# A change to a kernel

A Trainium2 kernel in raw Bass for eight cores. Each change is traced through the code before it is run; then its result is given, and at the end why.

## The inputs

From the reference program:

~~~python
D_MODEL = 1024
BATCH = 4
SEQ = 4096
DEPTH = 1
DEC_BATCH = 32
DEC_SEQ = 32
PAST_LEN = 2048
CHUNK = 64
Q_BLOCK = 128
PLE_DIM = 256
EPS = 1e-6
A_HEADS = D_MODEL // 128
A_DIM = 64
A_VDIM = 2 * A_DIM
R_HEADS = D_MODEL // 128
R_DK = 64
R_DV = 128
ROPE_BASE = 10000.0
D_FF = -(-8 * D_MODEL // (3 * 256)) * 256
IN_WIDTHS = (
    A_HEADS * 2 * A_DIM,
    A_HEADS * 2 * A_DIM,
    A_HEADS * A_VDIM,
    R_HEADS * R_DK,
    R_HEADS * R_DK,
    R_HEADS * R_DV,
    R_HEADS * R_DV,
    D_MODEL,
    D_MODEL,
)
IN_WIDTH = sum(IN_WIDTHS)
def setup_inputs(seed: int = 0) -> dict:
    key = jax.random.key(seed)
    ks = jax.random.split(key, 24)
    f32 = jnp.float32
    def nrm(k, shape, s):
        return jax.random.normal(k, shape, f32) * s
    def gain(k, shape):
        return 1.0 + 0.02 * jax.random.normal(k, shape, f32)
    return {
        "x_prompt": nrm(ks[0], (BATCH, SEQ, D_MODEL), 1.0),
        "x_sample": nrm(ks[1], (DEC_BATCH, DEC_SEQ, D_MODEL), 1.0),
        "cache_attn_k": nrm(ks[2], (DEPTH, DEC_BATCH, PAST_LEN, A_HEADS, 2 * A_DIM), 1.0),
        "cache_attn_v": nrm(ks[3], (DEPTH, DEC_BATCH, PAST_LEN, A_HEADS, A_VDIM), 1.0),
        "state_ret": nrm(ks[4], (DEPTH, DEC_BATCH, R_HEADS, R_DK, R_DV), 0.5),
        "p_prompt": nrm(ks[5], (DEPTH, BATCH, SEQ, PLE_DIM), 1.0),
        "p_sample": nrm(ks[6], (DEPTH, DEC_BATCH, DEC_SEQ, PLE_DIM), 1.0),
        "w_in": nrm(ks[7], (DEPTH, D_MODEL, IN_WIDTH), D_MODEL ** -0.5),
        "g_mix_norm": gain(ks[8], (DEPTH, D_MODEL)),
        "g_q_norm": gain(ks[9], (DEPTH, A_DIM)),
        "g_k_norm": gain(ks[10], (DEPTH, A_DIM)),
        "lam_q": nrm(ks[11], (DEPTH, 2, A_DIM), 0.1),
        "lam_k": nrm(ks[12], (DEPTH, 2, A_DIM), 0.1),
        "g_sub_norm": gain(ks[13], (DEPTH, A_VDIM)),
        "g_ret_norm": gain(ks[14], (DEPTH, R_HEADS, R_DV)),
        "w_o": nrm(ks[15], (DEPTH, D_MODEL, D_MODEL), D_MODEL ** -0.5),
        "g_ffn_norm": gain(ks[16], (DEPTH, D_MODEL)),
        "w_ff_gate": nrm(ks[17], (DEPTH, D_MODEL, D_FF), D_MODEL ** -0.5),
        "w_ff_up": nrm(ks[18], (DEPTH, D_MODEL, D_FF), D_MODEL ** -0.5),
        "w_ff_down": nrm(ks[19], (DEPTH, D_FF, D_MODEL), D_FF ** -0.5),
        "g_ple_norm": gain(ks[20], (DEPTH, D_MODEL)),
        "w_ple": nrm(ks[21], (DEPTH, PLE_DIM, D_MODEL), PLE_DIM ** -0.5),
        "w_ple_gate": nrm(ks[22], (DEPTH, D_MODEL, D_MODEL), D_MODEL ** -0.5),
    }
~~~

## The kernel

This version passes the check below. Parts that the changes do not touch are left out, as marked.

~~~python
import math
import numpy as np
from contextlib import ExitStack
import concourse.bass as bass
import concourse.mybir as mybir
from concourse.bass_utils import run_bass_kernel_spmd
F32 = mybir.dt.float32
BF16 = mybir.dt.bfloat16
AF = mybir.ActivationFunctionType
ALU = mybir.AluOpType
AX = mybir.AxisListType
D = 1024
NH = 8
# ... lines 14 to 18 left out
EPS = 1e-6
NOWN = 17
NOTH = 16
NLB = NOWN + NOTH
SAMP = 16
# ... lines 24 to 31 left out
def bc_rows(dram_ap_1d_tensor, offset, n, nparts=128):
    return bass.AP(dram_ap_1d_tensor, offset, [[0, nparts], [1, n]])
# ... lines 34 to 59 left out
def attention_tiles():
    tiles, n = [], 0
    halves = [(136 * h + HALF_FIRST + (HALF_STEP if h < NH - 1 else HALF_STEP_LAST) * c, h, c) for h in range(NH) for c in range(8)]
    def put_halves(upto):
        while halves and halves[0][0] <= upto:
            _, h, c = halves.pop(0)
# ... lines 66 to 70 left out
            tiles.extend(("P", h, i, g) for g in range(i + 1))
# ... lines 72 to 75 left out
def last_of_block(tile):
    kind, _, i, g = tile
# ... lines 78 to 82 left out
        if tiles[k][0] == "P":
# ... lines 84 to 89 left out
            items.append((("S",) + tiles[k], cost(k, "S")))
        if k >= AHEAD:
            items.append((("V",) + tiles[k - AHEAD], cost(k - AHEAD, "V")))
# ... lines 93 to 143 left out
HT_SLOTS = 2
# ... lines 145 to 149 left out
    for end, item in TENSOR:
        kind = item[0]
        if kind in "OXY" and item[3] < 3 or kind == "V" and not last_of_block(item[1:]):
# ... lines 153 to 189 left out
GA_RING, R_RING, Q_RING = 12, 11, 11
# ... lines 191 to 217 left out
class Need:
    def __init__(self, e):
        self.e, self.met = e, {}
    def wait_ge(self, sem, count):
        if count > self.met.get(sem.name, 0):
            self.met[sem.name] = count
            self.e.wait_ge(sem, count)
def build_program():
    nc = bass.Bass("TRN2", target_bir_lowering=False)
    def din(name, shape, dt=F32):
        return nc.dram_tensor(name, list(shape), dt, kind="ExternalInput").ap()
    def dout(name, shape, dt=F32):
        return nc.dram_tensor(name, list(shape), dt, kind="ExternalOutput").ap()
    env = dict(nc=nc)
    for name, shape in [
            ("x_own", [NOWN * 128, D]), ("x_oth", [NOTH * 128, D]), ("p_own", [NOWN * 128, PLE]), ("ckT", [4, NH, 128, PAST]),
            ("cvp", [4, NH, 128, 16 * 128]), ("sr", [NH, 64, 4 * 128]), ("w_in", [NH, 128, 8 * 1024]), ("w_o", [D, D]),
            ("w_g", [D, DFF]), ("w_u", [D, DFF]), ("w_d", [DFF, D]), ("w_ple", [PLE, D]), ("w_pg", [D, D]), ("g_mix", [1, D]),
# ... lines 236 to 242 stand in the diff
        env[name] = dout(name, shape)
    env["hT_scr"] = nc.dram_tensor("hT_scr", [NLB, 128, 8 * 128], BF16).ap()
    with ExitStack() as top:
        def sb(stack, name, shape, dt=F32):
            return stack.enter_context(nc.sbuf_tensor(name, list(shape), dt))
        def sem(name):
            return top.enter_context(nc.semaphore(name))
        env.update(sem=sem, sb=sb, psum=top.enter_context(nc.psum_tensor("psum", [128, 4096], F32)),
                   ident=sb(top, "ident", [128, 128], BF16), epsT=sb(top, "epsT", [128, 1]),
                   mixT=sb(top, "mixT", [128, NH, NOWN * 128], BF16), W=sb(top, "W", [128, 2, 8, 1024], BF16), wo_in=sem("wo_in"))
# ... lines 253 to 260 left out
def norm_phase(st, nc, sem, sb, psum, ident, epsT, x_own, x_oth, g_mix, c_ident, hT_scr, **_):
    NX, NB = 6, 3
# ... lines 263 to 277 left out
    def pT(n):
        b = 4 + n % 4
        return psum[:, b * 512:(b + 1) * 512].bitcast(BF16)
    with nc.Block() as block:
# ... lines 282 to 331 left out
        def tensor_engine(e):
            q = Need(e)
            q.wait_ge(id_cast, 1)
            for n in range(N):
# ... lines 336 to 338 left out
                for kt in range(8):
                    mm = e.transpose(out=pT(n)[:, kt * 128:(kt + 1) * 128], in_=hb[:, n % NB, kt * 128:(kt + 1) * 128],
                                     identity=ident[:, :])
                mm.then_inc(hT_filled, 1)
        def gpsimd_engine(e):
            q = Need(e)
            for n, lb in enumerate(A_ORDER):
                q.wait_ge(hs_odd if n % 2 else hs_even, n // 2 + 1)
                e.dma_start(out=hT_scr[lb], in_=hs[:, n % NB, :]).then_inc(hs_out[n % NB], 16)
# ... lines 348 to 351 left out
        block.vector(vector_engine)
# ... lines 353 to 359 stand in the diff
    cat = sb(st, "cat", [128, 2, NH])
    epsr = sb(st, "epsr", [128, 2, NH])
# ... lines 362 to 369 stand in the diff
    lex = sb(st, "lex", [128, 2])
# ... lines 371 to 373 left out
    KT = sb(st, "KT", [128, 2, NLB, 128], BF16)
    V = sb(st, "V", [128, 2, NLB, 130], BF16)
    QT = sb(st, "QTz", [128, Q_RING + 1, 2, 128], BF16)
# ... lines 377 to 383 stand in the diff
    ss = sb(st, "ss", [128, 6])
    lns = sb(st, "lns", [128, 6])
    rs = sb(st, "rs", [128, 6])
    knb = sb(st, "knb", [128, 2, 3, 128], BF16)
# ... lines 388 to 401 stand in the diff
    sg = sb(st, "sg", [128, 4, 128])
    GA = sb(st, "GA", [128, GA_RING + 1, 128])
    R = sb(st, "R", [128, R_RING + 1, 128])
    orb = sb(st, "orb", [128, 2, 128])
    ssr, lnr = [sb(st, n, [128, 2]) for n in ("ssr", "lnr")]
    rsr = sb(st, "rsr", [128, R_RING + 1])
    PT = sb(st, "PT", [128, 4, 512], BF16)
    oa = sb(st, "oa", [128, 258])
    oas = sb(st, "oas", [128, 258])
    l2r, lr = [sb(st, n, [128, 1]) for n in ("l2r", "lr")]
    el, ssu, lnu, rsu = [sb(st, n, [128, MERGE_RING]) for n in ("el", "ssu", "lnu", "rsu")]
# ... lines 413 to 416 left out
    def sems(*names):
        return [sem("B_" + n) for n in names]
    def slots(name, n):
# ... lines 420 to 426 stand in the diff
    proj_filled, proj_drained, x_filled, x_drained, S_done, AT_done = sems("proj_filled", "proj_drained", "x_filled", "x_drained", "S", "AT")
    s_filled, exp_done, pv_done, oa_drained = sems("s_filled", "exp", "pv", "oa_drained")
    lns_done, Lg_done, Ls_done, Sg_done, lnr_done, lnu_done = sems("lns", "Lg", "Ls", "Sg", "lnr", "lnu")
    sq_done, ss_done, rs_done, kn_done, knb_done, rt1_done, rt2_done, rot_done, kf_done, vr_done = sems(
        "sq", "ss", "rs", "kn", "knb", "rt1", "rt2", "rot", "kf", "vr")
    R_done = sem("B_R")
    sa_done, ga_done, sg_done, Sf_done, Sbf_done, ssr_done, rsr_done = sems(
        "sa", "ga", "sg", "Sf", "Sbf", "ssr", "rsr")
    l2r_done, lr_done, el_done, u_done, ssu_done, rsu_done, An_done, mixb_done = sems(
        "l2r", "lr", "el", "u", "ssu", "rsu", "An", "mixb")
# ... lines 437 to 443 stand in the diff
        return SHARED[(kind,) + divmod(u, NOWN)]
# ... lines 445 to 451 left out
    with nc.Block() as block:
        def sync_engine(e):
            q = Need(e)
            def fetch_hT(u):
# ... lines 456 to 459 left out
                e.dma_start(out=hT[:, u % HT_SLOTS, 0:n, :, :], in_=hT_scr[2 * t:2 * t + n].rearrange("b p (k c) -> p b k c", k=8)).then_inc(
                    ht_in[u % HT_SLOTS], 16)
# ... lines 462 to 473 stand in the diff
                if 1 <= u < NSTEP - HT_SLOTS + 1:
                    fetch_hT(u + HT_SLOTS - 1)
                if t == 3 and h:
                    q.wait_ge(x_drained, SHARED["MS", h - 1])
                    e.dma_start(out=ret_s[h - 1], in_=s0h[:, :, :].rearrange("d s e -> d (s e)")).then_inc(ret_s_out, 16)
                    q.wait_ge(Sf_done, 2 * h)
                    e.dma_start(out=ret_p[h - 1], in_=Sf[:, 1, :]).then_inc(ret_p_out, 16)
                if t == 3:
                    q.wait_ge(ret_s_out, 16 * h)
                    e.dma_start(out=s0h[:, :, :], in_=sr[h].rearrange("d (s e) -> d s e", s=4)).then_inc(s0_in, 16)
                q.wait_ge(kf_done, u + 1)
                e.dma_start(out=k_own[tok, h * 128:(h + 1) * 128], in_=kf[:, u % 2, :]).then_inc(k_out[u % 2], 16)
                q.wait_ge(proj_drained, fill_no("Y", h, t) + 1)
                e.dma_start(out=v_own[tok, h * 128:(h + 1) * 128], in_=zy[:, u % 2, 0:128]).then_inc(v_out[u % 2], 16)
# ... lines 488 to 496 left out
        def tensor_engine(e):
            q = Need(e)
            def project(kind, h, t, p):
# ... lines 500 to 505 left out
                for kt in (2 * p, 2 * p + 1):
                    mm = e.matmul(bank(b, 0, w), lhsT=hT[:, u % HT_SLOTS, 1 if kind == "O" else 0, kt, :], rhs=W[:, h % 2, kt, c0:c0 + w],
                                  start=(kt == 0), stop=(kt == 7))
                if p == 3:
                    mm.then_inc(proj_filled, 1)
            def hold_shared(item):
                q.wait_ge(x_drained, SHARED[item] - 1)
            def turn(h, t):
                u = 17 * h + t
                hold_shared(("T", h, t))
                q.wait_ge(knb_done, u + 1)
                for j in range(3 if t < SAMP else 2):
# ... lines 518 to 524 stand in the diff
                hold_shared(("R", h, t))
                if u < NSTEP:
# ... lines 527 to 536 stand in the diff
                    q.wait_ge(AT_done, v)
                    q.wait_ge(Sbf_done, v + 1)
                    if v % NOWN < SAMP:
# ... lines 540 to 556 stand in the diff
                b = SCORE_BANKS[n % len(SCORE_BANKS)]
                u = 17 * h + (i if kind == "P" else SAMP)
                q.wait_ge(exp_done, n - len(SCORE_BANKS) + 1)
                q.wait_ge(x_drained, shared("T", u))
# ... lines 561 to 568 stand in the diff
                else:
                    s = 32 * (i // 2)
                    queries = QT[:, slot(u, Q_RING), :, s:s + 32]
                    if g == 0:
                        q.wait_ge(kc_in[i % 2], 16 * (4 * h + i // 2 + 1))
                        for k in range(8):
# ... lines 575 to 582 stand in the diff
                end = ("E", h, i) if kind == "P" else ("E", h, SAMP, i)
                ob = sums_bank(end)
# ... lines 585 to 588 left out
                q.wait_ge(exp_done, n + 1)
                if kind == "P":
                    for k in range(2):
                        for m in range(2):
                            mm = e.matmul(bank(ob, m * 129, (m + 1) * 129), lhsT=PT[:, n % 4, k * 256 + m * 128:k * 256 + (m + 1) * 128],
# ... lines 594 to 613 stand in the diff
                hold_shared(("TM", blocks))
                for k, block_ in enumerate(blocks):
# ... lines 616 to 621 stand in the diff
                    project(*item)
                elif kind == "T":
# ... lines 624 to 628 left out
                elif kind == "S":
                    scores(*item[1:])
                elif kind == "V":
# ... lines 632 to 634 left out
        def scalar_engine(e):
# ... lines 636 to 638 left out
            def evict(kind, h, t):
# ... lines 640 to 647 left out
                if kind == "O":
                    e.activation(out=z[:, u % 2, ZO:ZO + 448], in_=bank(b, 0, 448), func=AF.Copy).then_inc(proj_drained, 1)
                elif kind == "X":
                    e.activation(out=z[:, u % 2, 0:512], in_=bank(b), func=AF.Copy)
                    e.activation(out=Eg[:, u % 2, 0:128], in_=bank(b, 0, 128), func=AF.Exp, scale=-1.0).then_inc(proj_drained, 1)
                else:
                    q.wait_ge(v_out[u % 2], 16 * (u // 2))
                    e.activation(out=zy[:, u % 2, :], in_=bank(b, 0, 256), func=AF.Copy)
                    e.activation(out=Eg[:, u % 2, 128:384], in_=bank(b, 256, 512), func=AF.Exp, scale=-1.0).then_inc(proj_drained, 1)
            def weights(kind, h, i, g):
                n = TILE[kind, h, i, g]
                w = tile_size(kind, g)
# ... lines 660 to 668 stand in the diff
                q.wait_ge(rs_done, u)
                q.wait_ge(kn_done, u)
                e.activation(out=lns[:, 0:n], in_=ss[:, 0:n], func=AF.Ln, scale=1.0 / 64, bias=epsT[:, :]).then_inc(lns_done, 1)
                q.wait_ge(lns_done, u + 1)
                e.activation(out=rs[:, 0:n], in_=lns[:, 0:n], func=AF.Exp, scale=-0.5).then_inc(rs_done, 1)
            def gate_logs(h, t):
# ... lines 675 to 677 left out
                e.activation(out=Eg[:, u % 2, :], in_=Eg[:, u % 2, :], func=AF.Ln, bias=one[:, :]).then_inc(Lg_done, 1)
            def gate_values(h, t):
                u = 17 * h + t
                q.wait_ge(Ls_done, u + 1)
                e.activation(out=Eg[:, u % 2, 128:384], in_=Eg[:, u % 2, 128:384], func=AF.Exp, scale=-1.0).then_inc(Sg_done, 1)
# ... lines 683 to 699 left out
            for item in ORDER:
# ... lines 701 to 712 left out
                    block_scale(*item[1:])
                elif kind == "S":
# ... lines 715 to 721 stand in the diff
            e.memset(one[:, :], 1.0)
            e.tensor_scalar(out=gsubs[:, :], in0=gsubs[:, :], scalar1=1.0 - LAM_INIT, scalar2=None, op0=ALU.mult).then_inc(gains_done, 1)
# ... lines 724 to 726 left out
            e.tensor_scalar(out=neglam[:, :], in0=ldif[:, :], scalar1=-LAM_INIT, scalar2=None, op0=ALU.add).then_inc(lam_done, 1)
            q.wait_ge(pads_set, 1)
            e.tensor_copy(out=V[:, 0, 1, 128:129], in_=ov[:, :])
            e.tensor_copy(out=V[:, 1, 1, 128:129], in_=ov[:, :]).then_inc(ov_set, 1)
            q.wait_ge(gains_done, 1)
            q.wait_ge(lam_done, 1)
            def heads_of(u, n, c0, w):
                return bass.AP(z, (u % 2) * 960 + c0, [[1920, 128], [192, n], [1, w]])
            def norms(h, t):
# ... lines 736 to 739 left out
                e.tensor_tensor(out=kn[:, 0:n, :], in0=src, in1=src, op=ALU.mult).then_inc(sq_done, 1)
                q.wait_ge(sq_done, u + 1)
                q.wait_ge(lns_done, u)
                e.tensor_reduce(out=ss[:, 0:2 * n], in_=kn[:, 0:n, :].rearrange("p j (c d) -> p (j c) d", c=2), axis=AX.X, op=ALU.add).then_inc(ss_done, 1)
            def normalise(h, t):
# ... lines 745 to 747 left out
                e.tensor_tensor(out=kn[:, 0:n, :].rearrange("p j (c d) -> p j c d", c=2),
                                in0=bass.AP(z, (u % 2) * 960 + ZQ, [[1920, 128], [192, n], [64, 2], [1, 64]]),
                                in1=bass.AP(rs, 0, [[6, 128], [2, n], [1, 2], [0, 64]]), op=ALU.mult).then_inc(kn_done, 1)
# ... lines 751 to 758 stand in the diff
                                in0=bass.AP(z, (u % 2) * 960 + ZQ + 128, [[1920, 128], [192, n], [32, 2], [1, 32]]),
# ... lines 760 to 770 stand in the diff
                q.wait_ge(sg_done, u - 1)
                e.tensor_tensor(out=sa[:, u % 2, :], in0=Eg[:, u % 2, 256:384], in1=z[:, u % 2, ZG:ZG + 128], op=ALU.mult).then_inc(sa_done, 1)
            def evict_turn(h, t):
                u = 17 * h + t
                q.wait_ge(x_filled, SHARED["T", h, t])
                if t < SAMP:
                    e.tensor_copy(out=KT[:, h % 2, 2 * t:2 * t + 2, :], in_=pT[:, 128:384].rearrange("p (b c) -> p b c", b=2))
                else:
# ... lines 779 to 800 stand in the diff
                k = 1 if t == SAMP else 0
                e.scalar_tensor_tensor(out=AT[:, u % 2, :], in0=pAT, scalar=cat[:, k, h:h + 1], in1=tri[:, k, :], op0=ALU.mult,
                                       op1=ALU.mult).then_inc(AT_done if u else x_drained, 1)
            def evict_retention(v):
                q.wait_ge(x_filled, shared("R", v + 1))
                q.wait_ge(R_done, v - 1)
                e.tensor_copy(out=orb[:, v % 2, :], in_=pOR).then_inc(x_drained, 1)
            def retention_norm(v):
                q.wait_ge(x_drained, shared("R", v + 1))
                q.wait_ge(lnr_done, v - 1)
                q.wait_ge(ssr_done, v)
                e.scalar_tensor_tensor(out=junk[:, 0, :], in0=orb[:, v % 2, :], scalar=1.0, in1=orb[:, v % 2, :], op0=ALU.mult, op1=ALU.mult,
                                       accum_out=ssr[:, v % 2:v % 2 + 1]).then_inc(ssr_done, 1)
            def advance_streams(h):
# ... lines 815 to 821 stand in the diff
                q.wait_ge(pv_done, TILE[tile] + 1)
                b = sums_bank(item)
                if i == SAMP:
                    o = oas[:, :]
                    rows = slice(32 * (m // 2), 32 * (m // 2) + 32)
                    if m % 2 == 0:
                        e.tensor_copy(out=oas[rows, :], in_=psum[rows, b * 512:b * 512 + 258]).then_inc(oa_drained, 1)
                    else:
                        q.wait_ge(oa_drained, BLOCK_END["E", h, i, m - 1])
                        e.tensor_tensor(out=oas[rows, :], in0=psum[rows, b * 512:b * 512 + 258], in1=oas[rows, :], op=ALU.add).then_inc(
# ... lines 832 to 872 left out
            def evict_mix(blocks):
                q.wait_ge(x_filled, SHARED["TM", blocks])
                for k, (h, i) in enumerate(blocks):
                    mm = e.tensor_copy(out=mixT[:, h, i * 128:(i + 1) * 128], in_=pT[:, k * 128:(k + 1) * 128])
# ... lines 877 to 904 left out
        def gpsimd_engine(e):
# ... lines 906 to 911 left out
            def load_cache(n):
# ... lines 913 to 917 left out
                e.dma_start(out=Vc[:, half, :, 0:128],
                            in_=cvp[m, h, :, half * 1024:half * 1024 + 1024].rearrange("p (b d) -> p b d", b=8)).then_inc(vc_in[half], 16)
            def swing(h, t):
                u, n = 17 * h + t, 3 if t < SAMP else 2
                q.wait_ge(proj_drained, fill_no("X", h, t) + 1)
                q.wait_ge(rot_done, u - 1)
                e.tensor_tensor(out=rt2[:, u % 2, 0:n, :].rearrange("p j (a b) -> p j a b", a=2),
                                in0=bass.AP(z, (u % 2) * 960 + ZQ + 160, [[1920, 128], [192, n], [-32, 2], [1, 32]]),
                                in1=bass.AP(sinT, t * 192, [[NOWN * 192, 128], [64, n], [32, 2], [1, 32]]), op=ALU.mult).then_inc(rt2_done, 1)
            def key_out(h, t):
# ... lines 928 to 934 stand in the diff
                q.wait_ge(proj_drained, fill_no("Y", h, t) + 1)
                if h >= 2 and t in (0, SAMP):
                    q.wait_ge(pv_done, last_tile["P" if t == 0 else "C", h - 2] + 1)
                if u >= 4:
                    q.wait_ge(x_filled, shared("R", u - 3))
                own = 2 if t == SAMP else 0
                if t < SAMP:
                    e.tensor_copy(out=V[:, h % 2, 2 * t + 1, 0:128], in_=z[:, u % 2, ZOV:ZOV + 128])
                    e.tensor_scalar(out=vrp[:, u % 4, 1, :], in0=z[:, u % 2, ZOV + 128:ZOV + 256], scalar1=dec[:, 1, h:h + 1], scalar2=0.0,
                                    op0=ALU.mult, op1=ALU.add)
# ... lines 945 to 957 left out
            def branch_gate(h, t):
# ... lines 959 to 962 left out
                e.tensor_tensor(out=GA[:, slot(u, GA_RING), :], in0=Eg[:, u % 2, 128:256], in1=gsubs[:, :], op=ALU.mult).then_inc(ga_done, 1)
            def swish(h, t):
                u = 17 * h + t
                q.wait_ge(sa_done, u + 1)
                e.tensor_tensor(out=sg[:, u % 4, :], in0=sa[:, u % 2, :], in1=grns[:, h * 128:(h + 1) * 128], op=ALU.mult).then_inc(sg_done, 1)
            def gate_retention(v):
                q.wait_ge(x_drained, shared("R", v + 1))
# ... lines 970 to 972 left out
                e.tensor_tensor(out=R[:, slot(v, R_RING), :], in0=orb[:, v % 2, :], in1=sg[:, v % 4, :], op=ALU.mult).then_inc(R_done, 1)
            def state_copy(h, t):
                u = 17 * h + t
                if t == SAMP:
# ... lines 977 to 993 stand in the diff
                kind = item[0]
                if kind == "SW":
                    swing(*item[1:])
# ... lines 997 to 1060 left out
    for _ in range(11):
# ... lines 1062 to 1076 left out
    end = {item: at for at, item in TENSOR_C}
    for at, item in TENSOR_C:
        kind, b = item[0], item[-1]
# ... lines 1080 to 1111 left out
def output_phase(st, nc, sem, sb, psum, ident, epsT, mixT, W, wo_in, x_own, p_own, w_g, w_u, w_d, w_ple, w_pg, g_ffn, g_ple,
# ... lines 1113 to 1159 left out
    with nc.Block() as block:
# ... lines 1161 to 1216 left out
        def tensor_engine(e):
            q = Need(e)
            def out_project(b):
# ... lines 1220 to 1222 left out
                for n in range(2):
                    for hh in range(8):
                        mm = e.matmul(banks("P", k, n * 512, (n + 1) * 512), lhsT=mixT[:, hh, b * 128:(b + 1) * 128],
                                      rhs=Wo[:, hh, n * 512:(n + 1) * 512], start=(hh == 0), stop=(hh == 7))
                mm.then_inc(filled["P"][k % 2], 1)
            def turn(s, b):
# ... lines 1229 to 1231 left out
                for kt in range(8):
                    mm = e.transpose(out=banks("U", k).bitcast(BF16)[:, kt * 128:(kt + 1) * 128],
                                     in_=hb[:, (NOWN * s + b) % 2, kt * 128:(kt + 1) * 128], identity=ident[:, :])
                mm.then_inc(filled["U"][k % 2], 1)
            def gate_up(f, c):
# ... lines 1237 to 1239 left out
                for w, w_in_, ring in ((Wg, wg_in, "G"), (Wu, wu_in, "U")):
# ... lines 1241 to 1243 left out
                    for kt in range(8):
                        mm = e.matmul(banks(ring, k, 0, c1 - c0), lhsT=w[:, slab % 2, kt, (f % 2) * 128:(f % 2 + 1) * 128],
                                      rhs=hT2[:, kt, c0:c1], start=(kt == 0), stop=(kt == 7))
                    mm.then_inc(filled[ring][k % 2], 1)
            def down(g, b):
# ... lines 1249 to 1255 left out
                for n in range(2):
                    for fl in range(w):
                        mm = e.matmul(banks("P", k, n * 512, (n + 1) * 512), lhsT=actT[:, g % 2, fl, b * 128:(b + 1) * 128],
                                      rhs=Wd[:, g % 2, fl, n * 512:(n + 1) * 512], start=(fl == 0), stop=(fl == w - 1))
                mm.then_inc(filled["P"][k % 2], 1)
            def turn_ple(b):
# ... lines 1262 to 1264 left out
                for k2 in range(2):
                    mm = e.transpose(out=banks("U", k).bitcast(BF16)[:, k2 * 128:(k2 + 1) * 128],
                                     in_=pb[:, b % 2, k2 * 128:(k2 + 1) * 128], identity=ident[:, :])
                mm.then_inc(filled["U"][k % 2], 1)
            def ple_gate(b):
# ... lines 1270 to 1273 left out
                for n in range(2):
                    for kt in range(8):
                        mm = e.matmul(banks("P", k, n * 512, (n + 1) * 512), lhsT=hT2[:, kt, b * 128:(b + 1) * 128],
# ... lines 1277 to 1280 left out
                for n, ring in enumerate(("G", "G2")):
                    k = FILL_C[ring, "PG", b]
                    hold(q, "G", k)
                    for k2 in range(2):
                        mm = e.matmul(banks("G", k), lhsT=plT[:, b % 2, k2, :], rhs=Wple[:, k2, n * 512:(n + 1) * 512],
# ... lines 1286 to 1357 left out
                e.tensor_tensor(out=x1[:, b, :], in0=banks("P", k), in1=xt[:, b % 2, :], op=ALU.add).then_inc(drained["P"][k % 2], 1)
# ... lines 1359 to 1377 left out
                e.tensor_tensor(out=x1[:, b, :], in0=banks("P", k), in1=x1[:, b, :], op=ALU.add).then_inc(drained["P"][k % 2], 1)
# ... lines 1379 to 1384 left out
                    e.tensor_tensor(out=xt[:, b % 2, half], in0=banks("G", k), in1=xt[:, b % 2, half], op=ALU.mult).then_inc(
                        drained["G"][k % 2], 1)
# ... lines 1387 to 1404 left out
def _consts(p):
# ... lines 1406 to 1421 left out
    c["c_sin"] = np.ascontiguousarray(np.stack([-sin, sin], axis=-2).transpose(2, 0, 1, 3, 4))
    log_g = np.log1p(-np.exp2(-5.0 - np.arange(NH, dtype=np.float64)))
    kscale = 64 ** -0.5
    j = r.astype(np.float64)[:, None]
    dec = [np.exp(log_g * (255.0 - j)) * kscale, np.exp(log_g * (127.0 - j)) * kscale, np.exp(log_g * (31.0 - j % 32)) * kscale]
    dec += [np.where(r[:, None] // 32 == s, dec[2], 0.0) for s in range(4)]
    c["c_dec"] = np.stack(dec, axis=1).astype(f32)
    cat = np.stack([np.exp(-256.0 * log_g), np.exp(-32.0 * log_g)])
    c["c_cat"] = np.ascontiguousarray(np.broadcast_to(cat, (128, 2, NH))).astype(f32)
    epsr = [EPS * np.exp(-2.0 * log_g * (j + 1.0)), EPS * np.exp(-2.0 * log_g * (j % 32 + 1.0))]
    c["c_epsr"] = np.stack(epsr, axis=1).astype(f32)
    tri = (r[:, None] <= r[None, :])
    same = (r[:, None] // 32 == r[None, :] // 32)
    c["c_tri"] = np.stack([tri, tri & same], axis=1).astype(f32)
# ... lines 1436 to 1442 stand in the diff
    for h in range(NH):
        cols = [w[:, 5120 + h * 128: 5120 + (h + 1) * 128],
# ... lines 1445 to 1452 left out
        segs.append(np.concatenate(cols, axis=1).reshape(8, 128, 1024).transpose(1, 0, 2).reshape(128, 8 * 1024))
    return np.ascontiguousarray(np.stack(segs, axis=0))
def make_in_maps(inputs):
# ... lines 1456 to 1475 left out
    for c in range(8):
        b, p = c // 2, c % 2
        own = list(range(p, 32, 2))
# ... lines 1479 to 1490 left out
def assemble(results):
# ... lines 1492 to 1499 left out
    for c in range(8):
        b, p = c // 2, c % 2
        own = list(range(p, 32, 2))
# ... lines 1503 to 1522 left out
~~~

## The check

Each version is built for the chip and then run in the instruction-level simulator with its race detector on. The run must end, and the outputs must be finite and agree with the reference within bounds. A version can fail by a data race, a semaphore race, a deadlock, NaN or inf, wrong values, a read of memory that it has not written, or a refusal by the build. The simulator fills memory that was never written with NaN and refuses most reads of bytes that still belong to an earlier tile.

## Change 1, to the kernel above

~~~diff
--- before.py
+++ after.py
@@ -236,7 +236,7 @@
             ("g_ffn", [1, D]), ("g_ple", [1, D]), ("g_q", [1, 64]), ("g_k", [1, 64]), ("g_sub", [1, 128]), ("g_rn", [1, NH * 128]),
             ("lam_q", [1, 128]), ("lam_k", [1, 128]), ("c_ident", [128, 128]), ("c_cos", [128, NOWN, 3, 32]),
             ("c_sin", [128, NOWN, 3, 2, 32]), ("c_dec", [128, 7, NH]), ("c_cat", [128, 2, NH]), ("c_epsr", [128, 2, NH]),
-            ("c_tri", [128, 2, 128]), ("c_chn", [64, 4, NH]), ("c_ov", [128, 1]), ("c_mrow", [1, 256])]:
+            ("c_tri", [128, 2, 128]), ("c_chn", [64, 4, NH]), ("c_ov", [128, 1]), ("c_mrow", [128, 256]), ("c_smask", [128, 4])]:
         env[name] = din(name, shape)
     for name, shape in [("y_own", [NOWN * 128, D]), ("k_own", [NOWN * 128, D]), ("v_own", [NOWN * 128, D]),
                         ("ret_p", [NH, 64, 128]), ("ret_s", [NH, 64, 4 * 128])]:
@@ -353,7 +353,7 @@
         block.tensor(tensor_engine)
         block.gpsimd(gpsimd_engine)
 def attention_phase(st, nc, sem, sb, psum, ident, epsT, mixT, W, wo_in, w_o, ckT, cvp, sr, w_in, g_q, g_k, g_sub, g_rn, lam_q, lam_k, c_cos,
-                    c_sin, c_dec, c_cat, c_epsr, c_tri, c_chn, c_ov, c_mrow, k_own, v_own, ret_p, ret_s, hT_scr, **_):
+                    c_sin, c_dec, c_cat, c_epsr, c_tri, c_chn, c_ov, c_mrow, c_smask, k_own, v_own, ret_p, ret_s, hT_scr, **_):
     cosT = sb(st, "cosT", [128, NOWN, 3, 32])
     sinT = sb(st, "sinT", [128, NOWN, 3, 2, 32])
     dec = sb(st, "dec", [128, 7, NH])
@@ -362,8 +362,9 @@
     tri = sb(st, "tri", [128, 2, 128])
     chn = sb(st, "chn", [64, 4, NH])
     ov = sb(st, "ov", [128, 1])
-    mrow = sb(st, "mrow", [1, 256], BF16)
-    G = sb(st, "G", [128, 6, 64])
+    mrow = sb(st, "mrow", [128, 256], BF16)
+    smask = sb(st, "smask", [128, 4])
+    G = sb(st, "G", [128, 3, 64])
     gsubs = sb(st, "gsubs", [128, 128])
     grns = sb(st, "grns", [128, NH * 128])
     lred = sb(st, "lred", [128, 2])
@@ -377,7 +378,7 @@
     KcT = sb(st, "KcT", [128, 2, PAST // 2], BF16)
     Vc = sb(st, "Vc", [128, 2, 8, 130], BF16)
     s0h = sb(st, "s0h", [64, 4, 128])
-    s0b = sb(st, "s0b", [64, 4, 128], BF16)
+    s0b = sb(st, "s0b", [128, 4, 128], BF16)
     z = sb(st, "z", [128, 2, 960])
     zy = sb(st, "zy", [128, 2, 256])
     kn = sb(st, "kn", [128, 3, 128])
@@ -388,14 +389,14 @@
     kf = sb(st, "kf", [128, 2, 128])
     rt1 = sb(st, "rt1", [128, 3, 64])
     rt2 = sb(st, "rt2", [128, 2, 3, 64])
-    rot = sb(st, "rot", [128, 4, 3, 64], BF16)
+    rot = sb(st, "rot", [128, 4, 256], BF16)
     vrp = sb(st, "vrp", [128, 4, 2, 128], BF16)
     vrs = sb(st, "vrs", [128, 4, 128], BF16)
-    trT = sb(st, "trT", [64, 3, 2, 128], BF16)
+    trT = sb(st, "trT", [128, 3, 2, 128], BF16)
     AT = sb(st, "AT", [128, 2, 128], BF16)
     S = sb(st, "S", [64, 128])
     Sf = sb(st, "Sf", [64, 2, 128])
-    Sbf = sb(st, "Sbf", [64, 2, 128], BF16)
+    Sbf = sb(st, "Sbf", [128, 2, 128], BF16)
     Eg = sb(st, "Eg", [128, 2, 384])
     one = sb(st, "one", [128, 1])
     sa = sb(st, "sa", [128, 2, 128])
@@ -420,7 +421,7 @@
         return [sem("B_%s%d" % (name, k)) for k in range(n)]
     consts_in, lprod_done, lred_done, lex_done, ldif_done, lam_done, gains_done, pads_set, ov_set = sems(
         "consts_in", "lprod", "lred", "lex", "ldif", "lam", "gains", "pads_set", "ov_set")
-    mrow_in = sem("B_mrow_in")
+    mrow_in, rot_set = sem("B_mrow_in"), sem("B_rot_set")
     w_got, kc_in, vc_in, k_out, v_out = [slots(n, 2) for n in ("w_in", "kc_in", "vc_in", "k_out", "v_out")]
     ht_in = slots("ht_in", HT_SLOTS)
     s0_in, ret_s_out, ret_p_out = sems("s0_in", "ret_s_out", "ret_p_out")
@@ -437,7 +438,11 @@
     def bank(b, c0=0, c1=512):
         return psum[:, b * 512 + c0:b * 512 + c1]
     pT = bank(4).bitcast(BF16)
-    pM, pAT, pOR, pMF, pMS = bank(4, 0, 128)[0:64, :], bank(4, 128, 256), bank(4, 256, 384), bank(4, 384, 512)[0:64, :], bank(4)[0:64, :]
+    pM, pAT, pOR, pMF, pMS = bank(4, 0, 128), bank(4, 128, 256), bank(4, 256, 384), bank(4, 384, 512), bank(4)
+    def rotated(u, j):
+        return rot[:, u % 4, 64 * j:64 * j + 128]
+    def spread(n, c):
+        return bass.AP(PT, n % 4 * 512 + c, [[2048, 128], [0, 4], [1, 32]])
     merged = [item[1:] for item in ORDER if item[0] == "EN"]
     MERGE = {b: n for n, b in enumerate(merged)}
     def shared(kind, u):
@@ -462,12 +467,12 @@
             for u in range(HT_SLOTS):
                 fetch_hT(u)
             for dst, src in [(cosT[:, :, :, :], c_cos), (sinT[:, :, :, :, :], c_sin), (dec[:, :, :], c_dec), (cat[:, :, :], c_cat),
-                             (epsr[:, :, :], c_epsr), (tri[:, :, :], c_tri), (chn[:, :, :], c_chn), (ov[:, :], c_ov),
+                             (epsr[:, :, :], c_epsr), (tri[:, :, :], c_tri), (chn[:, :, :], c_chn), (ov[:, :], c_ov), (smask[:, :], c_smask),
                              (gsubs[:, :], bc_rows(g_sub.tensor, 0, 128)), (grns[:, :], bc_rows(g_rn.tensor, 0, NH * 128)),
                              (kf[:, 0, :], bc_rows(lam_q.tensor, 0, 128)), (kf[:, 1, :], bc_rows(lam_k.tensor, 0, 128))]:
                 e.dma_start(out=dst, in_=src).then_inc(consts_in, 16)
-            for j in range(6):
-                e.dma_start(out=G[:, j, :], in_=bc_rows((g_q if j < 2 else g_k).tensor, 0, 64)).then_inc(consts_in, 16)
+            for j in range(3):
+                e.dma_start(out=G[:, j, :], in_=bc_rows((g_k if j else g_q).tensor, 0, 64)).then_inc(consts_in, 16)
             for u in range(NSTEP):
                 h, t = divmod(u, NOWN)
                 tok = slice(t * 128, (t + 1) * 128)
@@ -518,7 +523,7 @@
                     e.transpose(out=pT[:, j * 128:(j + 1) * 128], in_=knb[:, u % 2, j, :], identity=ident[:, :])
                 q.wait_ge(rot_done, u + 1)
                 for j in range(2):
-                    mm = e.transpose(out=pT[0:64, (3 + j) * 128:(4 + j) * 128], in_=rot[:, u % 4, j, :], identity=ident[:, :])
+                    mm = e.transpose(out=pT[:, (3 + j) * 128:(4 + j) * 128], in_=rotated(u, j), identity=ident[:, :])
                 mm.then_inc(x_filled, 1)
             def retention(h, t):
                 u = 17 * h + t
@@ -527,10 +532,10 @@
                     q.wait_ge(vr_done, u + 1)
                     if t < SAMP:
                         if t:
-                            e.matmul(pM, lhsT=rot[:, (u - 1) % 4, 1, :], rhs=vrp[:, (u - 1) % 4, 0, :], start=True, stop=False)
-                        e.matmul(pM, lhsT=rot[:, u % 4, 2, :], rhs=vrp[:, u % 4, 1, :], start=(t == 0), stop=True)
+                            e.matmul(pM, lhsT=rotated(u - 1, 1), rhs=vrp[:, (u - 1) % 4, 0, :], start=True, stop=False)
+                        e.matmul(pM, lhsT=rotated(u, 2), rhs=vrp[:, u % 4, 1, :], start=(t == 0), stop=True)
                     else:
-                        e.matmul(pMF, lhsT=rot[:, (u - 1) % 4, 1, :], rhs=vrp[:, (u - 1) % 4, 0, :], start=True, stop=True)
+                        e.matmul(pMF, lhsT=rotated(u - 1, 1), rhs=vrp[:, (u - 1) % 4, 0, :], start=True, stop=True)
                     mm = e.matmul(pAT, lhsT=trT[:, u % 3, 1, :], rhs=trT[:, u % 3, 0, :], start=True, stop=True)
                 if u:
                     v = u - 1
@@ -540,17 +545,16 @@
                         e.matmul(pOR, lhsT=AT[:, v % 2, :], rhs=vrp[:, v % 4, 0, :], start=True, stop=False)
                         mm = e.matmul(pOR, lhsT=trT[:, v % 3, 0, :], rhs=Sbf[:, v % 2, :], start=False, stop=True)
                     else:
+                        e.matmul(pOR, lhsT=AT[:, v % 2, :], rhs=vrp[:, v % 4, 0, :], start=True, stop=False, skip_group_check=True)
                         for s in range(4):
                             own = slice(32 * s, 32 * s + 32)
-                            e.matmul(pOR[own, :], lhsT=AT[:, v % 2, own], rhs=vrp[:, v % 4, 0, :], start=True, stop=False,
-                                     tile_position=(0, 32 * s))
-                            mm = e.matmul(pOR[own, :], lhsT=trT[:, v % 3, 0, own], rhs=s0b[:, s, :], start=False, stop=True,
-                                          tile_position=(0, 32 * s))
+                            mm = e.matmul(pOR[own, :], lhsT=trT[:, v % 3, 0, own], rhs=s0b[:, s, :], start=False, stop=(s == 3),
+                                          skip_group_check=True, tile_position=(0, 32 * s))
                 mm.then_inc(x_filled, 1)
             def stream_states(h):
                 u = 17 * h + SAMP
                 hold_shared(("MS", h))
-                e.matmul(pMS, lhsT=rot[:, u % 4, 1, :], rhs=vrs[:, :, :].rearrange("p s c -> p (s c)"), start=True, stop=True).then_inc(
+                e.matmul(pMS, lhsT=rotated(u, 1), rhs=vrs[:, :, :].rearrange("p s c -> p (s c)"), start=True, stop=True).then_inc(
                     x_filled, 1)
             def scores(kind, h, i, g):
                 n = TILE[kind, h, i, g]
@@ -561,8 +565,8 @@
                 if kind == "P":
                     queries = QT[:, slot(u, Q_RING), :, :].rearrange("p m q -> p (m q)")
                     if g == i:
-                        e.matmul(bank(b, 0, 256).rearrange("p (m q) -> p m q", m=2)[:, :, 0:64], lhsT=mrow[0:1, 0:128],
-                                 rhs=mrow[0:1, 128:256].rearrange("p (m q) -> p m q", m=2), start=True, stop=False, skip_group_check=True)
+                        e.matmul(bank(b, 0, 256).rearrange("p (m q) -> p m q", m=2)[:, :, 0:64], lhsT=mrow[:, 0:128],
+                                 rhs=mrow[:, 128:256].rearrange("p (m q) -> p m q", m=2), start=True, stop=False, skip_group_check=True)
                     for k in range(2):
                         mm = e.matmul(bank(b, k * 256, (k + 1) * 256), lhsT=KT[:, h % 2, 2 * g + k, :], rhs=queries,
                                       start=(k == 1 or g < i), stop=True, skip_group_check=True)
@@ -575,8 +579,7 @@
                             mm = e.matmul(bank(b, k * 64, (k + 1) * 64), lhsT=KcT[:, i % 2, k * 128:(k + 1) * 128], rhs=queries,
                                           start=True, stop=True)
                     else:
-                        mm = e.matmul(psum[s:s + 32, b * 512:b * 512 + 64], lhsT=KT[:, h % 2, 32, s:s + 32], rhs=queries, start=True,
-                                      stop=True, tile_position=(0, s))
+                        mm = e.matmul(bank(b, 0, 64), lhsT=KT[:, h % 2, 32, :], rhs=queries, start=True, stop=True)
                 mm.then_inc(s_filled, 1)
             def weigh(kind, h, i, g):
                 n = TILE[kind, h, i, g]
@@ -594,20 +597,13 @@
                                           rhs=V[:, h % 2, 2 * g + k, 0:129], start=(g == 0 and k == 0 and m == 0),
                                           stop=(g == i and k == 1 and m == 1), skip_group_check=True)
                 else:
-                    s = 32 * (i // 2)
-                    rows = slice(s, s + 32)
                     q.wait_ge(vc_in[i % 2], 16 * (4 * h + i // 2 + 1))
                     for k in range(8 if g == 0 else 1):
                         for m in range(2):
-                            c = k * 64 + m * 32
-                            out = psum[rows, ob * 512 + m * 129:ob * 512 + (m + 1) * 129]
-                            if g == 0:
-                                mm = e.matmul(out, lhsT=PT[:, n % 4, c:c + 32], rhs=Vc[:, i % 2, k, 0:129],
-                                              start=(k == 0 and m == 0), stop=(i % 2 == 0 and k == 7 and m == 1), skip_group_check=True,
-                                              tile_position=(0, s))
-                            else:
-                                mm = e.matmul(out, lhsT=PT[rows, n % 4, c:c + 32], rhs=V[rows, h % 2, 32, 0:129], start=False,
-                                              stop=(m == 1), skip_group_check=True, tile_position=(s, s))
+                            mm = e.matmul(bank(ob, m * 129, (m + 1) * 129), lhsT=spread(n, k * 64 + m * 32),
+                                          rhs=Vc[:, i % 2, k, 0:129] if g == 0 else V[:, h % 2, 32, 0:129],
+                                          start=(g == 0 and k == 0 and m == 0), stop=(g == i % 2 and k == 7 * (1 - g) and m == 1),
+                                          skip_group_check=True)
                 mm.then_inc(pv_done, 1)
             def turn_mix(blocks):
                 q.wait_ge(mixb_done, MERGE[blocks[-1]] + 1)
@@ -616,6 +612,7 @@
                     mm = e.transpose(out=pT[:, k * 128:(k + 1) * 128], in_=mixb[:, MERGE[block_] % MERGE_RING, :], identity=ident[:, :])
                 mm.then_inc(x_filled, 1)
             q.wait_ge(mrow_in, 16)
+            q.wait_ge(pads_set, 1)
             for item in TENSOR:
                 kind = item[0]
                 if kind in ("O", "X", "Y"):
@@ -660,9 +657,12 @@
                 b = SCORE_BANKS[n % len(SCORE_BANKS)]
                 q.wait_ge(s_filled, n + 1)
                 q.wait_ge(pv_done, n - 3)
-                rows = slice(0, 128) if w == 512 else slice(32 * (i // 2), 32 * (i // 2) + 32)
-                e.activation(out=PT[rows, n % 4, 0:w], in_=psum[rows, b * 512:b * 512 + w], func=AF.Exp,
-                             scale=0.125).then_inc(exp_done, 1)
+                if w == 512:
+                    e.activation(out=PT[:, n % 4, 0:w], in_=bank(b, 0, w), func=AF.Exp, scale=0.125).then_inc(exp_done, 1)
+                else:
+                    q.wait_ge(consts_in, 16 * 16)
+                    e.activation(out=PT[:, n % 4, 0:w], in_=bank(b, 0, w), func=AF.Exp, scale=0.125,
+                                 bias=smask[:, i // 2:i // 2 + 1]).then_inc(exp_done, 1)
             def key_scales(h, t):
                 u, n = 17 * h + t, 6 if t < SAMP else 4
                 q.wait_ge(ss_done, u + 1)
@@ -715,7 +715,7 @@
                     weights(*item[1:])
         def vector_engine(e):
             q = Need(e)
-            q.wait_ge(consts_in, 16 * 18)
+            q.wait_ge(consts_in, 16 * 16)
             e.tensor_tensor(out=An[:, :], in0=kf[:, 0, :], in1=kf[:, 1, :], op=ALU.mult).then_inc(lprod_done, 1)
             q.wait_ge(lprod_done, 1)
             e.tensor_reduce(out=lred[:, :], in_=An[:, :].rearrange("p (c d) -> p c d", c=2), axis=AX.X, op=ALU.add).then_inc(lred_done, 1)
@@ -751,8 +751,9 @@
                 q.wait_ge(kn_done, u + 1)
                 if u >= 2:
                     q.wait_ge(x_filled, shared("T", u - 2))
-                e.tensor_tensor(out=knb[:, u % 2, 0:n, :], in0=kn[:, 0:n, :],
-                                in1=G[:, 0:2 * n, :].rearrange("p (j c) d -> p j (c d)", c=2), op=ALU.mult).then_inc(knb_done, 1)
+                e.tensor_tensor(out=knb[:, u % 2, 0:n, :].rearrange("p j (c d) -> p j c d", c=2),
+                                in0=kn[:, 0:n, :].rearrange("p j (c d) -> p j c d", c=2),
+                                in1=bass.AP(G, 0, [[192, 128], [64, n], [0, 2], [1, 64]]), op=ALU.mult).then_inc(knb_done, 1)
             def rotate(h, t):
                 u, n = 17 * h + t, 3 if t < SAMP else 2
                 e.tensor_tensor(out=rt1[:, 0:n, :].rearrange("p j (a b) -> p j a b", a=2),
@@ -760,11 +761,12 @@
                                 in1=bass.AP(cosT, t * 96, [[NOWN * 96, 128], [32, n], [0, 2], [1, 32]]), op=ALU.mult).then_inc(rt1_done, 1)
                 q.wait_ge(rt1_done, u + 1)
                 q.wait_ge(rt2_done, u + 1)
+                q.wait_ge(rot_set, 1)
                 if u >= 4:
                     q.wait_ge(x_filled, shared("R", u - 3))
                     if (u - 4) % NOWN == SAMP:
                         q.wait_ge(x_filled, SHARED["MS", (u - 4) // NOWN])
-                e.tensor_tensor(out=rot[:, u % 4, 0:n, :], in0=rt1[:, 0:n, :], in1=rt2[:, u % 2, 0:n, :], op=ALU.add).then_inc(rot_done, 1)
+                e.tensor_tensor(out=rot[:, u % 4, 0:64 * n].rearrange("p (j d) -> p j d", d=64), in0=rt1[:, 0:n, :], in1=rt2[:, u % 2, 0:n, :], op=ALU.add).then_inc(rot_done, 1)
             def gates(h, t):
                 u = 17 * h + t
                 q.wait_ge(Sg_done, u + 1)
@@ -779,22 +781,22 @@
                     e.tensor_copy(out=KT[:, h % 2, 32, :], in_=pT[:, 128:256])
                 for m in range(2):
                     e.tensor_copy(out=QT[64 * m:64 * m + 64, slot(u, Q_RING), m, :], in_=pT[64 * m:64 * m + 64, 0:128])
-                e.tensor_copy(out=trT[:, u % 3, :, :], in_=pT[0:64, 384:640].rearrange("p (j c) -> p j c", j=2)).then_inc(x_drained, 1)
+                e.tensor_copy(out=trT[0:64, u % 3, :, :], in_=pT[0:64, 384:640].rearrange("p (j c) -> p j c", j=2)).then_inc(x_drained, 1)
             def advance_state(h, t):
                 u = 17 * h + t
                 q.wait_ge(x_filled, SHARED["R", h, t])
                 if t == 0:
                     q.wait_ge(Sf_done, 2 * h)
                     q.wait_ge(Sbf_done, u)
-                    e.tensor_copy(out=S[:, :], in_=pM).then_inc(S_done, 1)
+                    e.tensor_copy(out=S[:, :], in_=pM[0:64, :]).then_inc(S_done, 1)
                 elif t < SAMP:
                     q.wait_ge(S_done, u)
                     q.wait_ge(Sbf_done, u)
-                    e.scalar_tensor_tensor(out=S[:, :], in0=S[:, :], scalar=chn[:, 0, h:h + 1], in1=pM, op0=ALU.mult,
+                    e.scalar_tensor_tensor(out=S[:, :], in0=S[:, :], scalar=chn[:, 0, h:h + 1], in1=pM[0:64, :], op0=ALU.mult,
                                            op1=ALU.add).then_inc(S_done, 1)
                 else:
                     q.wait_ge(ret_p_out, 16 * h)
-                    e.tensor_scalar(out=Sf[:, 0, :], in0=pMF, scalar1=chn[:, 2, h:h + 1], scalar2=None, op0=ALU.mult).then_inc(S_done, 1)
+                    e.tensor_scalar(out=Sf[:, 0, :], in0=pMF[0:64, :], scalar1=chn[:, 2, h:h + 1], scalar2=None, op0=ALU.mult).then_inc(S_done, 1)
                     q.wait_ge(S_done, u + 1)
                     e.scalar_tensor_tensor(out=Sf[:, 1, :], in0=S[:, :], scalar=chn[:, 1, h:h + 1], in1=Sf[:, 0, :], op0=ALU.mult,
                                            op1=ALU.add).then_inc(Sf_done, 2)
@@ -815,7 +817,7 @@
                 q.wait_ge(x_filled, SHARED["MS", h])
                 q.wait_ge(Sbf_done, 17 * h + 17)
                 e.scalar_tensor_tensor(out=s0h[:, :, :], in0=s0h[:, :, :], scalar=chn[:, 3, h:h + 1],
-                                       in1=pMS.rearrange("d (s c) -> d s c", s=4), op0=ALU.mult, op1=ALU.add).then_inc(x_drained, 1)
+                                       in1=pMS[0:64, :].rearrange("d (s c) -> d s c", s=4), op0=ALU.mult, op1=ALU.add).then_inc(x_drained, 1)
             def block_end(h, i, m=0):
                 item = ("E", h, i, m) if i == SAMP else ("E", h, i)
                 tile = ("P", h, i, i) if i < SAMP else ("C", h, m, m % 2)
@@ -928,7 +930,7 @@
                 u = 17 * h + t
                 q.wait_ge(kn_done, u + 1)
                 q.wait_ge(k_out[u % 2], 16 * (u // 2))
-                e.tensor_tensor(out=kf[:, u % 2, :], in0=kn[:, 1, :], in1=G[:, 2:4, :].rearrange("p c d -> p (c d)"),
+                e.tensor_tensor(out=kf[:, u % 2, :], in0=kn[:, 1, :], in1=G[:, 1:3, :].rearrange("p c d -> p (c d)"),
                                 op=ALU.mult).then_inc(kf_done, 1)
             def values(h, t):
                 u = 17 * h + t
@@ -977,17 +979,21 @@
                     q.wait_ge(s0_in, 16 * (h + 1))
                     if h:
                         q.wait_ge(x_filled, shared("R", 17 * h))
-                    e.tensor_copy(out=s0b[:, :, :], in_=s0h[:, :, :]).then_inc(Sbf_done, 1)
+                    e.tensor_copy(out=s0b[0:64, :, :], in_=s0h[:, :, :]).then_inc(Sbf_done, 1)
                     return
                 q.wait_ge(S_done, u + 1)
                 if u >= 2:
                     q.wait_ge(x_filled, shared("R", u - 1))
-                e.tensor_copy(out=Sbf[:, u % 2, :], in_=S[:, :]).then_inc(Sbf_done, 1)
+                e.tensor_copy(out=Sbf[0:64, u % 2, :], in_=S[:, :]).then_inc(Sbf_done, 1)
             e.dma_start(out=mrow[:, :], in_=c_mrow).then_inc(mrow_in, 16)
             for k in range(0, 8, 2):
                 load_weights(0, k)
             e.memset(V[:, :, :, 128:130], 1.0)
             e.memset(Vc[:, :, :, 128:130], 1.0)
+            e.memset(rot[:, :, :], 0.0).then_inc(rot_set, 1)
+            e.memset(trT[64:128, :, :, :], 0.0)
+            e.memset(Sbf[64:128, :, :], 0.0)
+            e.memset(s0b[64:128, :, :], 0.0)
             e.memset(QT[:, :, :, :], 0.0).then_inc(pads_set, 1)
             q.wait_ge(gains_done, 1)
             for item in ORDER:
@@ -1436,7 +1442,8 @@
     chn = np.stack([np.exp(256.0 * log_g), np.exp(128.0 * log_g), np.exp(-128.0 * log_g), np.exp(32.0 * log_g)])
     c["c_chn"] = np.ascontiguousarray(np.broadcast_to(chn, (64, 4, NH))).astype(f32)
     c["c_ov"] = np.full((128, 1), 1.0 if p == 1 else 0.0, dtype=f32)
-    c["c_mrow"] = np.concatenate([np.where(r >= 64, -30000.0, 0.0), np.ones(128)]).reshape(1, 256).astype(f32)
+    c["c_mrow"] = np.concatenate([np.outer(r == 0, np.where(r >= 64, -30000.0, 0.0)), np.outer(r == 0, np.ones(128))], axis=1).astype(f32)
+    c["c_smask"] = np.where(r[:, None] // 32 == np.arange(4), 0.0, -30000.0).astype(f32)
     return c
 def _perm_w_in(w):
     segs = []
~~~

### Trace

**Step 1, the hunks in order.**
- Inputs: `c_mrow` becomes [128, 256]; `c_smask` [128, 4] is new.
- The signature of `attention_phase` gains `c_smask`.
- `mrow` has 128 partitions, `smask` is new, `G` shrinks from 6 to 3 rows.
- `s0b`, `trT`, `Sbf` grow from 64 to 128 partitions; `rot` becomes [128, 4, 256].
- A semaphore `rot_set` is added.
- `pM`, `pMF`, `pMS` lose their `[0:64, :]`; `rotated` and `spread` are new.
- Sync queue: one more constant DMA, three fewer for `G`.
- TensorE: 128-wide rotary transposes, 128-row state products, decode retention, mask product, own-token scores, decode weighing, and a wait on `pads_set`.
- ScalarE: the 64-wide exp takes a bias and a wait on `consts_in`.
- VectorE: constant count 16, `knb` with a broadcast `G`, `rotate` with a `rot_set` wait, evictions restricted to rows 0:64.
- GpSimd: `G[:, 1:3, :]`, copies into rows 0:64, four memsets.
- Host: two constants.

**Step 2, constant count.** The list holds cos, sin, dec, cat, epsr, tri, chn, ov, smask, gsubs, grns and two `kf` rows: 13. `for j in range(3)` adds 3. The total is 16, and both waits ask `16 * 16`, the full sum, so no partial count can satisfy them. Lines 636 to 638 and 906 to 911 are left out; no other printed line waits on `consts_in`.

**Step 3, `G`.** `(g_k if j else g_q)` gives row 0 = q, rows 1 and 2 = k. The pattern `[[192, 128], [64, n], [0, 2], [1, 64]]` reads row j twice: j=0 q, j=1 and j=2 k, ending at element 191. With n=2 it stops at row 1. `G[:, 1:3, :]` is g_k twice, 128 wide. The pattern `[[192, 128], [64, n], [0, 2], [1, 64]]` has three free dims, as the `rs` pattern in `normalise` also has; both are VectorE reads of SBUF.

**Step 4, `mrow`.** The host array is nonzero only in row 0, so 128-deep contraction gives the outer product of the old one-row form. Every partition is filled by the casting DMA on the GpSimd queue, where casts are allowed, and `q.wait_ge(mrow_in, 16)` precedes use.

**Step 5, does `rotated` read unwritten bytes?** j=0 covers columns 0:128, j=1 64:192, j=2 128:256, all inside 256. `rotate` writes 0:192 for t<16 and 0:128 at t=16. Columns 192:256 come only from the memset. TensorE waits `pads_set`, raised by the QT memset issued after the rot memset. Is that completion enough? Each Q7 core takes its queue in order and an instruction completes when all eight cores are done, as the GPSIMD page of the Trainium skill says, so completion of QT covers the memsets ahead of it. At u=16, slot 0, columns 128:192 hold u=12's values: finite and stale. They reach only output rows 64:128.

**Step 6, who reads rows 64:128?** `pT[0:64, 384:640]`, `pM[0:64, :]`, `pMF[0:64, :]` and `pMS[0:64, :]` cut them off. No junk enters SBUF.

**Step 7, rot ordering.** VectorE writes after `rot_set`, so the memset does not race it. Slot reuse: u=4 waits `shared("R", 1)`, the retention that reads `rotated(0, 1)`; u=20 also waits MS of head 0. The wider reads sit in the same instructions, so those counts still cover them.

**Step 8, zero halves.** `trT[64:128]`, `Sbf[64:128]` and `s0b[64:128]` are memset before `pads_set`. Later writers touch 0:64 only. The pAT and pOR products over 128 rows therefore add 0·0. `lhsT` and `rhs` both have 128 partitions in each call, `vrp` products included.

**Step 9, decode retention.** One product writes pOR for all 128 rows with `start=True`; each of the former four took 32 columns of the same AT with the same `vrp`, so it equals the former four. Its start clears the bits of bank 4, where pM/pAT/pMF also live. Could an open group lose its sum? In that call pM (start, then stop) and pAT are already finished, and clearing bits leaves data. The four column tiles then use start=False at (0, 0), (0, 32), (0, 64), (0, 96), each adding where the full product set bits. They share one row tile, and the last, s=3, carries `x_filled`.

**Step 10, wider writes to bank 4.** pM now touches rows 64:128 of columns 0:128. Could an earlier reader be caught? `hold_shared` waits `x_drained` up to the previous shared item before each use, whatever the rows.

**Step 11, own-token scores.** For i=3, s=32: queries are 2×32 columns; keys are all 128 of `KT[:, h%2, 32, :]`, written in full by `evict_turn` at t=16. The output is [128, 64]. The exp computes `0.125*x + smask[:, 1]`: rows 32:64 get bias 0, the rest -30000, giving 0. Bias follows scale, as the ScalarE page of the Trainium skill states. The pointer is fp32 [128, 1], its data guarded by `consts_in`. All 128 rows of PT are now written, with `pv_done, n - 3` protecting the slot.

**Step 12, `spread`.** The PT row is 4·512 = 2048 elements, matching the first step. At n%4=3, c=7·64+32=480, the last element is 1536+511=2047. Columns p take query p mod 32, so every quadrant holds the same sums; `block_end` reads rows 32·(m//2) onwards, the right copy. Is a step of 0 legal on the stationary operand? The column step is within the range given for fast weight load, and later dims are free element steps in the SBUF page; no page forbids it, though the Trainium skill shows no such load either. This is residual risk.

**Step 13, groups in the sums bank.** i=0: start at k=0, m=0; stop at g=0, k=7, m=1. i=7: start at g=0, and stop needs g=1, k=0, m=1. Columns 129:258 rely on bits cleared by the first start, now over all four quadrants, matching the rows written. For g=1, `V[:, h%2, 32, 0:129]` is finite in all rows (column 128 from the ones memset), and PT is 0 outside the sequence.

**Step 14, does writing all quadrants collide with a drain?** Formerly i wrote only one quadrant. If the hold in lines 585 to 588 let block m+1 start in the same bank while m drained, it would now race. Those lines are left out. `sums_bank` also serves prompt blocks that write all 128 rows; the hold itself cannot be read.

**Step 15, deadlock by `pads_set`.** GpSimd reaches the memsets after DMA issues only, as far as printed; VectorE already waited for it. No printed line makes them depend on TensorE.

**Step 16, space.** rot +512 bytes, smask +16, G -768 per partition; the other tensors already reserved their bytes on all partitions.

**Step 17, weighing.** No printed line yields a fault. The riskiest new access is the step-0 `spread` with its full-bank writes; its rows are closed by `psum[rows, b * 512:b * 512 + 258]`, and its PT data by `q.wait_ge(exp_done, n + 1)`. The forecast is a pass, with the unseen bank hold and the builder's view of the repeated stationary columns as the remaining doubt.

Verdict before the run: it passes the check (chance of passing: 83 in 100).

### Result

The version was refused by the build.

~~~text
AssertionError: matmul: the stationary operand (lhsT) lowers to [[2048, 128], [0, 4], [1, 32]], which must be a [K, M] pattern with exactly one free dimension (got 3 dims including the partition dim); slice or rearrange lhsT so its free dims merge (the compiler back end: "RHS AP can only have one free dimension")
  line 256, in build_program: attention_phase(st, **env)
  line 1031, in attention_phase: block.tensor(tensor_engine)
  line 629, in tensor_engine: weigh(*item[1:])
  line 603, in weigh: mm = e.matmul(bank(ob, m * 129, (m + 1) * 129), lhsT=spread(n, k * 64 + m * 32),
~~~

## Trying a fix

The message refuses the stationary operand made by `spread(n, k * 64 + m * 32)`. It lowers to `[[2048, 128], [0, 4], [1, 32]]`: 128 partitions and two free dims, where `lhsT` may have one. The zero step keeps the two from merging, since one step cannot repeat 32 columns four times. Step 12 weighed the zero step, not the number of dims. The change set this off by replacing the slice `c:c + 32`. A repair needs a one-dim `lhsT`. Materialising the copies would make 512 PT columns 2048, so the 32-column slice is the smaller cure, with output in the sequence's own quadrant, the only one `block_end` reads. The masked 128-row contraction of the own tokens stays. The other new `lhsT` operands, `rotated`, `mrow[:, 0:128]`, `KT[:, h % 2, 32, :]` and, in decode retention, `AT[:, v % 2, :]`, have one free dim.

~~~diff
--- before.py
+++ after.py
@@ -442,6 +442,4 @@
     def rotated(u, j):
         return rot[:, u % 4, 64 * j:64 * j + 128]
-    def spread(n, c):
-        return bass.AP(PT, n % 4 * 512 + c, [[2048, 128], [0, 4], [1, 32]])
     merged = [item[1:] for item in ORDER if item[0] == "EN"]
     MERGE = {b: n for n, b in enumerate(merged)}
@@ -598,11 +596,13 @@
                                           stop=(g == i and k == 1 and m == 1), skip_group_check=True)
                 else:
+                    s = 32 * (i // 2)
                     q.wait_ge(vc_in[i % 2], 16 * (4 * h + i // 2 + 1))
                     for k in range(8 if g == 0 else 1):
                         for m in range(2):
-                            mm = e.matmul(bank(ob, m * 129, (m + 1) * 129), lhsT=spread(n, k * 64 + m * 32),
+                            c = k * 64 + m * 32
+                            mm = e.matmul(psum[s:s + 32, ob * 512 + m * 129:ob * 512 + (m + 1) * 129], lhsT=PT[:, n % 4, c:c + 32],
                                           rhs=Vc[:, i % 2, k, 0:129] if g == 0 else V[:, h % 2, 32, 0:129],
                                           start=(g == 0 and k == 0 and m == 0), stop=(g == i % 2 and k == 7 * (1 - g) and m == 1),
-                                          skip_group_check=True)
+                                          skip_group_check=True, tile_position=(0, s))
                 mm.then_inc(pv_done, 1)
             def turn_mix(blocks):
~~~

The slice has one free dim, and 128 rows by 32 columns at `(0, s)` is the form the passing kernel used for cache tiles. For g=1 the rows of other sequences carry exp(-30000 + ...) = 0 against finite V, so the sums stay right. Output rows again match what `block_end` reads. The main doubt is a fault hidden behind the refusal, such as the decode retention group that mixes a full product with four column tiles. Chance of passing: 82 in 100.

The patched version failed with a data race.

~~~text
RaceCondition: Serialization hazard (Pool instruction with Q7 core 4 writing SBUF partitions 64-79 then Pool instruction with Q7 core 0 writing SBUF partitions 64-79): the earlier instruction is Pool instruction #45 and engine Pool is only synchronized with Pool instructions through #37 when the current instruction issues; two Q7 cores both reading, or both writing, the same 16 SBUF partitions at the same time can corrupt data and hang the Pool engine (seen on trn2 hardware). Make the Pool engine wait for the earlier instruction's completion before it issues the current one.
Earlier instruction:
I-33781 :  PL Memset out=[dt.bfloat16@rot_set:[[1024, 128], [1, 1024]]] mode=Const constant=0  update:S[B_rot_set]++1
Current instruction:
I-33782 :  PL Memset out=[dt.bfloat16@trT_set+49152:[[768, 64], [1, 768]]] mode=Const constant=0 
~~~

### A second try, on top of the first

The build now accepts every `lhsT`, so the first fault is gone, and the run shows another that the refusal hid. A Pool instruction counts its Q7 cores from the operand's start partition. The `rot` memset starts at 0, so core 4 writes partitions 64-79. The `trT[64:128]` memset starts at 64, so core 0 writes those same partitions. Pool is synchronised only through #37, while the `rot` memset is #45, and no wait stands between them. The `Sbf[64:128]` and `s0b[64:128]` memsets make the same slip, and the full `QT` memset after them meets core 0 again with core 4. Each pair needs a wait or one start partition. Starting all three memsets at partition 0 gives every core its usual 16 partitions throughout, and the upper halves are still zeroed.

~~~diff
--- before.py
+++ after.py
@@ -992,7 +992,7 @@
             e.memset(Vc[:, :, :, 128:130], 1.0)
             e.memset(rot[:, :, :], 0.0).then_inc(rot_set, 1)
-            e.memset(trT[64:128, :, :, :], 0.0)
-            e.memset(Sbf[64:128, :, :], 0.0)
-            e.memset(s0b[64:128, :, :], 0.0)
+            e.memset(trT[:, :, :, :], 0.0)
+            e.memset(Sbf[:, :, :], 0.0)
+            e.memset(s0b[:, :, :], 0.0)
             e.memset(QT[:, :, :, :], 0.0).then_inc(pads_set, 1)
             q.wait_ge(gains_done, 1)
~~~

All Pool memsets now start at partition 0, which closes the core overlap. The new risk is rows 0:64, now zeroed before their real writers. VectorE waits `pads_set` before `evict_turn` writes `trT`. On Pool, `state_copy` waits `S_done`, which VectorE raises after that wait, before `Sbf`, and `s0b` follows later in the queue. What may remain is a fault not yet reached, in the decode groups or their values. Chance of passing: 84 in 100.

The patched version passed the check.

The build accepts the patched version and the check passes, though it was not run on a chip. Both faults are cured, and no wait is added. Given up is the 128-row output of decode weighing, which again fills 32 rows from 32 stationary columns at `tile_position=(0, s)`; the 128-row masked contraction of the own tokens stays. Mending `Sbf` and `s0b` together with `trT` was not tested one by one.

## Why change 1 failed

Here the builder takes a stationary operand only if it has one free dimension after merging, and the message is the source of that rule. Before the change, contiguous slices such as `PT[:, n % 4, c:c + 32]` kept it. Before the change, the printed memsets there all began at partition 0, so each core kept its own partitions.

On a chip. The build refuses this version, so no program exists and nothing reaches a chip.

The trace in hindsight. Step 12 met the deciding line and let it go with "no page forbids it" and "This is residual risk". It checked the last element and the query that each column takes, but did not count the free dimensions of `lhsT`. The printed code gave a hint: each other printed `lhsT` has a single free dimension, while multi-dimensional patterns stand as `rhs` or output. The step also leaned on the column-step range for fast weight load, which bounds one step and says nothing of a repeated dimension.

Step 17's "No printed line yields a fault" is false, although it named that access as the riskiest.

Steps 5 and 8 looked at the memsets only for completion and coverage. Neither compared their start partitions, so the clash between a memset of `[64:128]` and a full one went unseen.

Step 14's doubt was about full-bank writes in decode weighing; the patched version writes one quadrant there.

To carry over. When a change hands a plain `matmul` (no `perf_mode=DoubleRow`) a hand-built `lhsT` pattern, count the free dimensions that remain after merging: a step-0 repeat outside a run cannot merge with it, and the builder takes only one. When it adds Pool instructions without waits between them, compare their start partitions too.
